# A change to a kernel

A Trainium2 kernel in Tile. Each change is traced through the code before it is run; then its result is given, and at the end why.

## The inputs

From the reference program:

~~~python
D_MODEL = 1024
BATCH = 1
SEQ = 512
DEPTH = 2
CHUNK = 64
N_EVEN = (DEPTH + 1) // 2
N_ODD = DEPTH // 2
EPS = 1e-6
POOL_WINDOWS = (2, 4, 8, 16)
POOL_GROUP = D_MODEL // 8
POOL_WIDTH = POOL_GROUP * len(POOL_WINDOWS)
SC_WIDTH = D_MODEL // 2
SC_GROUPS = 8
CONV_WIDTH = 3
AB_IN = POOL_WIDTH + 3 * SC_WIDTH
AB_OUT = POOL_WIDTH + SC_WIDTH
GLA_HEADS = 4
GLA_DK = D_MODEL // 2
GLA_DV = D_MODEL
GLA_HK = GLA_DK // GLA_HEADS
GLA_HV = GLA_DV // GLA_HEADS
GLA_RANK = 16
GLA_TAU = 16.0
GLA_IN = 2 * GLA_DK + 2 * GLA_DV + GLA_RANK
D_FF = 2816
kernel_name = "hybrid_pool_shortconv_gla_convffn"
_drawn_inputs = setup_inputs
def setup_inputs(seed: int = 0) -> dict:
    key = jax.random.key(seed)
    ks = jax.random.split(key, 24)
    nrm = jax.random.normal
    f = jnp.float32
    return {
        "x": nrm(ks[0], (BATCH, SEQ, D_MODEL), f),
        "mix_norm": 1.0 + 0.02 * nrm(ks[1], (DEPTH, D_MODEL), f),
        "ffn_norm": 1.0 + 0.02 * nrm(ks[2], (DEPTH, D_MODEL), f),
        "ab_w_in": nrm(ks[3], (N_EVEN, D_MODEL, AB_IN), f) * D_MODEL ** -0.5,
        "pool_w": nrm(ks[4], (N_EVEN, len(POOL_WINDOWS), POOL_GROUP, POOL_GROUP), f) * POOL_GROUP ** -0.5,
        "pool_b": 0.02 * nrm(ks[5], (N_EVEN, POOL_WIDTH), f),
        "pool_scale": 1.0 + 0.02 * nrm(ks[6], (N_EVEN, POOL_WIDTH), f),
        "sc_conv_w": nrm(ks[7], (N_EVEN, CONV_WIDTH, SC_WIDTH), f) * CONV_WIDTH ** -0.5,
        "sc_conv_b": 0.02 * nrm(ks[8], (N_EVEN, SC_WIDTH), f),
        "ab_w_out": nrm(ks[9], (N_EVEN, AB_OUT, D_MODEL), f) * AB_OUT ** -0.5,
        "gla_w_in": nrm(ks[10], (N_ODD, D_MODEL, GLA_IN), f) * D_MODEL ** -0.5,
        "gla_w_g2": nrm(ks[11], (N_ODD, GLA_RANK, GLA_DK), f) * GLA_RANK ** -0.5,
        "gla_b_g": 0.1 * nrm(ks[12], (N_ODD, GLA_DK), f),
        "gla_norm": 1.0 + 0.02 * nrm(ks[13], (N_ODD, GLA_HV), f),
        "gla_w_out": nrm(ks[14], (N_ODD, GLA_DV, D_MODEL), f) * GLA_DV ** -0.5,
        "ffn_w_up": nrm(ks[15], (DEPTH, D_MODEL, 2 * D_FF), f) * D_MODEL ** -0.5,
        "ffn_conv_w": nrm(ks[16], (DEPTH, CONV_WIDTH, D_FF), f) * CONV_WIDTH ** -0.5,
        "ffn_conv_b": 0.02 * nrm(ks[17], (DEPTH, D_FF), f),
        "ffn_w_down": nrm(ks[18], (DEPTH, D_FF, D_MODEL), f) * D_FF ** -0.5,
        "final_norm": 1.0 + 0.02 * nrm(ks[19], (D_MODEL,), f),
    }
def setup_inputs(seed=0):
    import zlib
    import numpy as np
    out = dict(_drawn_inputs(seed))
    spreads = {}
    factors = {'ffn_norm': 2.883,
     'pool_b': 3.753,
     'pool_scale': 4.369,
     'sc_conv_b': 4.108,
     'gla_b_g': 3.266,
     'gla_norm': 6.956,
     'ffn_conv_b': 4.32,
     'final_norm': 2.848}
    for name, (base, spread) in spreads.items():
        noise = np.random.default_rng([zlib.crc32(name.encode()), seed]).standard_normal(out[name].shape)
        drawn = base * np.exp(spread * noise) if base else spread * noise
        out[name] = __import__('jax').numpy.asarray(drawn.astype(out[name].dtype))
    for name, factor in factors.items():
        out[name] = (out[name] * factor).astype(out[name].dtype)
    return out
~~~

## The kernel

This version passes the check below. Parts that the changes do not touch are left out, as marked.

~~~python
from contextlib import ExitStack
import concourse.bass as bass
import concourse.tile as tile
from concourse import mybir
from concourse._compat import with_exitstack
F32 = mybir.dt.float32
F32R = mybir.dt.float32r
I32 = mybir.dt.int32
AF = mybir.ActivationFunctionType
ALU = mybir.AluOpType
P = 128
T = 512
D = 1024
KD = D // P
DFF = 2816
NF = DFF // P
WINDOWS = (2, 4, 8, 16)
CHUNK = 64
NCH = T // CHUNK
NTT = T // P
HEADS = 4
EPS = 1e-6
VG = 1040
RANK = 16
STACK = 96
VG_COLS = (272, 256, 256, 256)
VG_K = ((3, 3, 2), (4, 4), (4, 4), (4, 4))
WBLK = 1024
WPITCH = WBLK + 64
SKEW = 19
VG_SKEW = 48
# ... lines 32 to 37 stand in the diff
TILE_ORDER = (0, 4, 1, 5, 2, 6, 3, 7)
UNIT = 1.364
MM = 0.2272
PAIR = 7 * UNIT
PLAIN = 8 * UNIT
NORM = 0.46
PE_AT = {"p1": 0, "p2": 1, "p6": 3, "p5": 5, "p7": 6, "p4": 9, "p3": 11}
LEFT = {
    "p1": ("a1", 0), "p2": ("a1", 1), "p6": ("s2", 0), "p5": ("s31p", 1), "p7": ("s31p", 0), "p4": ("a2", 1),
    "p3": ("a2", 0),
}
DOWN_SEVEN = ("p1", "p2", "p6", "p5", "p7", "p3", "p4")
PE_AT_FIRST = {"p1": 0, "p2": 1, "p3": 2, "p6": 3, "p5": 4, "p7": 7, "p4": 9}
PE_AT_LAST = {"p1": 0, "p2": 1, "p6": 3, "p5": 5, "p7": 6, "p3": 7, "p4": 8}
NPLAIN = NF - KD
DOWN_K = (7, 7)
DOWN_AT = (0, 7)
NDOWN = 6
QUEUED = range(0)
COLS = {}
_n = 0
for _name, _w in (
    ("mix0", 8), ("mix1", 8), ("ffn0", 8), ("ffn1", 8), ("fin", 8),
    ("pool_b", 4), ("pool_scale", 4), ("sc_w", 12), ("sc_b", 4),
    ("b_g", 4), ("gnorm", 2),
    ("fw0", 66), ("fw1", 66), ("fb0", 22), ("fb1", 22),
):
    COLS[_name] = _n
# ... lines 66 to 72 stand in the diff
    big = ctx.enter_context(tc.tile_pool(name="big", bufs=NBIG))
    wp = ctx.enter_context(tc.tile_pool(name="wp", bufs=3))
    wsp = ctx.enter_context(tc.tile_pool(name="wsp", bufs=4))
    hp = ctx.enter_context(tc.tile_pool(name="hp", bufs=2))
    sp = ctx.enter_context(tc.tile_pool(name="sp", bufs=2))
    ps = ctx.enter_context(tc.tile_pool(name="ps", bufs=8, space=bass.MemoryType.PSUM))
    def slot(dt=F32, name="s"):
        return big.tile([P, T], dt, tag="s", name=name)
    stage = {}
    def open_stage(name, bufs=NSIDE):
        if "stack" in stage:
            stage["stack"].close()
        stage["stack"] = ctx.enter_context(ExitStack())
        stage[name] = stage["stack"].enter_context(tc.tile_pool(name=name, bufs=bufs))
    def side(dt=F32, name="s"):
        return stage["side"].tile([P, T], dt, tag="s", name=name)
    open_stage("side")
    def half(name):
        return hp.tile([P, H], F32, tag="h", name=name)
    def bank(name="ps"):
        return ps.tile([P, T], F32, tag="ps", name=name)
    xall = cp.tile([P, KD * T], F32, tag="x", name="xall")
    x3 = xall.rearrange("p (k t) -> p k t", k=KD)
    x = [xall[:, k * T : (k + 1) * T] for k in range(KD)]
    xh = [cp.tile([P, T], F32R, tag=f"xh{k}", name=f"xh{k}") for k in range(KD)]
    xl = [cp.tile([P, T], F32R, tag=f"xl{k}", name=f"xl{k}") for k in range(KD)]
    colt = cp.tile([P, NCOLS], F32, tag="cols", name="colt")
# ... lines 100 to 130 stand in the diff
    ones_r = cp.tile([P, P], F32R, tag="ones_r", name="ones_r")
    V.tensor_copy(ones_r, ones)
    sp.tile([P, 48], F32, tag="gap", name="gap", bufs=1)
    warm_in = sp.tile([P, 1], F32, tag="warm", name="warm_in", bufs=1)
    S.activation(warm_in, ones[:, 0:1], AF.Abs_reciprocal_sqrt)
    warm = ps.tile([P, T], F32, tag="ps", name="warm")
    def warm_up(n):
        for i in range(n):
            PE.matmul(warm[:, :P], ones, ones, start=True, stop=True)
    warm_up(9)
    eps_t = cp.tile([P, 1], F32, tag="eps", name="eps_t")
    V.memset(eps_t, EPS)
    half3 = cp.tile([P, 1], F32, tag="half3", name="half3")
    V.memset(half3, 1.5)
    ident = cp.tile([P, P], F32, tag="ident", name="ident")
    G.memset(ident, 1.0)
    G.affine_select(ident, ident, [[-1, P]], ALU.is_equal, 0.0, base=0, channel_multiplier=1)
    inv = cp.tile([P, 16], F32, tag="inv", name="inv")
    for t in range(16):
        G.memset(inv[:, t : t + 1], 1.0 / (t + 1))
    def f32(ap):
        return ap.bitcast(F32)
    def split(hi, lo, src):
        S.activation(hi, src, AF.Copy)
        V.tensor_tensor(lo, src, f32(hi), ALU.subtract)
    def down_blocks():
# ... lines 157 to 163 stand in the diff
                yield w_ab[b], KD, P
        for j in TILE_ORDER:
            yield w_abo[j], KD, P
        for l in range(2):
            for j, k0, kt in down_blocks():
                yield w_dn[l, j, :, k0 * P : (k0 + kt) * P], kt, P, SKEW * (l == 1 and j == KD - 1)
            if l == 0:
                off = 0
                for n, ks in zip(VG_COLS, VG_K):
                    for kt in ks:
                        yield w_vg[:, off : off + kt * n], kt, n, VG_SKEW
                        off += kt * n
                for i in range(8):
                    yield w_r[i], KD, P
                for j in TILE_ORDER:
                    yield w_go[j], KD, P
    NBLOCKS = sum(1 for _ in weight_order())
    order = weight_order()
    ready = []
    loads = []
    fetched = [0]
    def fetch_steps():
        src, kt, n, *skew = next(order)
        fetched[0] += 1
        m = kt * n
        h0 = skew[0] if skew else 0
        raw = wp.tile([P, WBLK], F32, tag="raw", name="raw")[:, :m]
        loads.append(nc.sync.dma_start(raw, src).ins)
        parts = []
        def high():
            parts.append(wsp.tile([P, WPITCH], F32R, tag="hi", name="hi")[:, h0 : h0 + m])
            S.activation(parts[0], raw, AF.Copy)
        def low():
            parts.append(wsp.tile([P, WPITCH], F32R, tag="lo", name="lo")[:, h0 : h0 + m])
            V.tensor_tensor(parts[1], raw, f32(parts[0]), ALU.subtract)
            ready.append([t.rearrange("p (k n) -> p k n", k=kt) for t in parts])
        return high, low
    def fetch():
        high, low = fetch_steps()
        high()
        low()
    def ensure(n):
        while fetched[0] < n:
            fetch()
    def weights():
        while len(ready) <= AHEAD and fetched[0] < NBLOCKS:
            fetch()
        return ready.pop(0)
    pending = []
    done = [0]
    def after(n, fn):
        pending.append((done[0] + n, fn))
    def tick():
        done[0] += 1
        due = [p for p in pending if p[0] <= done[0]]
        for p in due:
            pending.remove(p)
        for p in due:
            p[1]()
    def accumulate(out, wh, wl, ah, al, first=True, last=True, step=None, cut=0, loose=False):
        n = len(ah)
        if cut:
            accumulate(out, wh, wl, ah[:cut], al[:cut], first, False)
            accumulate(out, wh[:, cut:, :], wl[:, cut:, :], ah[cut:], al[cut:], False, last)
            return
        for i, (w, a) in enumerate(((wh, ah), (wh, al), (wl, ah))):
            for k in range(n):
                PE.matmul(
                    out, w[:, k, :], a[k], start=first and i == 0 and k == 0, stop=last and i == 2 and k == n - 1,
# ... lines 233 to 236 left out
    def project(rhs_h, rhs_l, fl, advance=True, cut=0):
        h, l = weights()
        o = bank(fl)
# ... lines 240 to 243 left out
    def pre_split(k, gname):
        done = S.activation(xh[k], x[k], AF.Copy, scale=col(gname, k))
        V.scalar_tensor_tensor(xl[k], x[k], col(gname, k), f32(xh[k]), ALU.mult, ALU.subtract)
        return done.ins
    def square_acc(k, acc, ts=slice(0, T)):
        if k == 0 and ts.start == 0:
            S.activation(acc[:, ts], x[0][:, ts], AF.Square)
            return
        sq = slot(name="sq")
        S.activation(sq[:, ts], x[k][:, ts], AF.Square)
        V.tensor_tensor(acc[:, ts], acc[:, ts], sq[:, ts], ALU.add)
# ... lines 255 to 265 left out
    def norm_wide(acc, width, name="rs"):
# ... lines 267 to 269 left out
        def totals():
            b.append(bank("ss"))
            PE.matmul(b[0], ones_r, ah, start=True, stop=False)
            PE.matmul(b[0], ones_r, al, start=False, stop=True)
        return rs, (
            lambda: S.activation(ah, acc, AF.Copy),
            lambda: V.tensor_tensor(al, acc, f32(ah), ALU.subtract),
# ... lines 277 to 283 left out
    def spread_small(y, n):
        b = bank("bc")[:, : n * P]
        for c in range(n):
            PE.matmul(
# ... lines 288 to 290 left out
    def sums(acc, c0=0, n=NTT):
        b = bank("ss")
        for c in range(n):
            PE.matmul(b[:, c : c + 1], acc[:, (c0 + c) * P : (c0 + c + 1) * P], ones[:, 0:1], start=True, stop=True)
        return b
    def norm_rows(acc, first, second):
        y4 = sp.tile([P, NTT], F32, tag="y4", name="y4")
        rs = slot(name="rs")
        after(first, lambda: rsqrt_small(y4, sums(acc)[:, :NTT], NTT, D))
        after(second, lambda: S.activation(rs, spread_small(y4, NTT), AF.Copy))
        return y4, rs
    def conv_steps(u, wname, bname, j, nj):
        acc = []
        def tap(i):
            if i == 0:
                acc.append(slot(name="cacc"))
                S.activation(acc[0], u, AF.Identity, bias=col(bname, j), scale=col(wname, 2 * nj + j))
            else:
                a = acc[0][:, i:]
                V.scalar_tensor_tensor(a, u[:, : T - i], col(wname, (2 - i) * nj + j), a, ALU.mult, ALU.add)
            return acc[0]
# ... lines 312 to 319 left out
    lo_t, hi_t = slice(0, H), slice(H, T)
    k1, k2 = range(HK), range(HK, KD)
    def mix_parts(i, gname, minus_gain):
# ... lines 323 to 326 left out
        def first_sum():
# ... lines 328 to 331 left out
            V.tensor_tensor(m["t"][0][:, lo_t], xg[:, lo_t], xg[:, hi_t], ALU.subtract)
        def sums():
# ... lines 334 to 339 left out
            V.scalar_tensor_tensor(ta[:, hi_t], x2[:, hi_t], gain, xg[:, hi_t], ALU.mult, ALU.subtract)
# ... lines 341 to 345 left out
        def low():
            parts = {}
            for n in (1, 0):
                lo = slot(F32R, "tl")
                V.tensor_tensor(lo, m["t"][n], f32(m["h"][n]), ALU.subtract)
# ... lines 351 to 353 left out
    def operands(mixed):
        def of_x(ks, ts):
            return [xh[k][:, ts] for k in ks], [xl[k][:, ts] for k in ks]
# ... lines 357 to 364 left out
    def at(t, fn):
        events.append((t, len(events), fn))
    planned = (mybir.EngineType.PE, mybir.EngineType.DVE, mybir.EngineType.Activation)
    tail = {}
    def run_plan():
        steps = sorted(events, key=lambda e: e[:2])
        events.clear()
        with tc.manual_schedule(engines=set(planned)):
            for n, (_, _, fn) in enumerate(steps):
# ... lines 374 to 387 left out
    def seven_weights(src, base, pool, sums, behind=False, lead=None, later=0.0, queued=False):
        w = {}
        def load_sum():
            s31 = w["s31"] = stage[pool].tile([P, WBLK], F32, tag="sum", name="s31", bufs=sums)
            part = src[:, None, D : D + QUARTER].broadcast_to([P, 2, QUARTER])
            nc.sync.dma_start(s31.rearrange("p (a n) -> p a n", a=2), part)
        def add_sum():
            part = src.rearrange("p (a n) -> p a n", a=4)[:, 0:4:3, :]
            with tc.issue_after(last_queued[-1]) if last_queued else ExitStack():
                G.dma_start(w["s31"].rearrange("p (a n) -> p a n", a=2), part, accum_op=ALU.add)
            last_queued.clear()
        def load_left():
            w["raw", 0] = wp.tile([P, WBLK], F32, tag="raw", name="raw")
            nc.sync.dma_start(w["raw", 0], src[:, :D])
        def load_right():
            w["raw", 1] = wp.tile([P, WBLK], F32, tag="raw", name="raw")
            nc.sync.dma_start(w["raw", 1][:, QUARTER:], src[:, D + QUARTER :])
        def tiles(kind, wide):
            if wide:
                return wsp.tile([P, WPITCH], F32R, tag=kind, name=kind)[:, SKEW : SKEW + WBLK]
            tag, bufs = "s" + kind[0], 2 if pool == "up" else 1
            return stage[pool].tile([P, T + 64], F32R, tag=tag, name=tag, bufs=bufs)[:, SKEW : SKEW + T]
        def high(name, src, wide=True):
            h = tiles("hi", wide)
            S.activation(h, src(), AF.Copy)
            w[name] = (h, src)
        def low(name, wide=True):
            h, src = w[name]
            lo = tiles("lo", wide)
            V.tensor_tensor(lo, src(), f32(h), ALU.subtract)
            w[name] = (h, lo)
        def queued_low(name):
            h, src = w[name]
            lo = tiles("lo", True)
            S.activation(lo, f32(h), AF.Copy, scale=-1.0)
            last_queued.append(G.dma_start(lo, src(), accum_op=ALU.add).ins)
            w[name] = (h, lo)
        def s2_sum():
            s2 = w["raw", 1][:, :QUARTER]
            V.scalar_tensor_tensor(
                s2, w["s31"][:, QUARTER:], -1.0, w["raw", 0][:, :QUARTER], ALU.mult, ALU.subtract
            )
        def s4_sum():
            s2 = w["raw", 1][:, :QUARTER]
            V.tensor_tensor(s2, w["raw", 0][:, QUARTER:], s2, ALU.subtract)
# ... lines 433 to 437 left out
        steps = (
            (lambda: high("a1", lambda: w["raw", 0])), (lambda: low("a1")), (lambda: high("s31p", lambda: w["s31"])),
            s2_sum, (lambda: high("s2", lambda: w["raw", 1][:, :QUARTER], False)), (lambda: low("s2", False)),
            s4_sum, (lambda: high("a2", lambda: w["raw", 1])), (lambda: (queued_low if queued else low)("s31p")), (lambda: low("a2")),
        )
        when = (-6.75, -4.35, -2.7, -2.4, -1.65, -0.95, -0.3, 1.55, 1.5, 3.3)
        if pool == "up":
            when = (*when[:7], *((2.2, 1.5, 4.4) if lead is not None else (0.4, 1.5, 3.3)))
        if pool == "gla":
            when = (*when[:7], 4.4, 1.5, 5.3)
        if lead is not None and lead < 2:
            when = ((-9.5, -7.6, 2.6, -8.3, -7.0, -6.0, -5.3, -4.5, 4.3, -2.6), (-3.9, -1.9, -1.2, -2.4, -1.65, -0.95, -0.3, 2.4, 1.5, 4.6))[lead]
        if queued:
            when = (*when[:2], -3.7, *when[3:8], -2.6, when[9])
        at(base - (18.0 if lead == 0 else 15.4), load_left)
        at(base - (13.0 if lead == 0 else 9.7), load_right)
        for n, (t, step) in enumerate(zip(when, steps)):
            at(base + t + ((0, 0, 1.2, 1.2, 0.6, 0.6)[lead or 0] if 3 <= n <= 6 else later if n == 0 else 0.0), step)
        return w
    def seven_product(w, b, ops, name, out, first, ts, only=None, low_last=False):
        if out not in b:
            b[out] = bank("st" + out)
        piece, side = LEFT[name]
        ks = [slice(side * QUARTER + k * P, side * QUARTER + (k + 1) * P) for k in range(HK)]
        h, lo = w[piece]
        ah, al = ops[name]()
        for i in range(3) if only is None else (only,):
            wt, a = ((h, ah), (lo, ah), (h, al))[i] if low_last else ((h, ah), (h, al), (lo, ah))[i]
            for k in range(HK):
                PE.matmul(
                    b[out][:, ts], wt[:, ks[k]], a[k],
                    start=first and i == 0 and k == 0, stop=i == 2 and k == HK - 1,
# ... lines 470 to 475 left out
    def mix_out(name, gname, acc, lead, fetched):
# ... lines 477 to 481 left out
        def part(n, ks, first, last):
            if first:
                o[n] = (bank(name), *ready.pop(0))
            out, h, lo = o[n]
            accumulate(out, h[:, ks, :], lo[:, ks, :], y_h[ks], y_l[ks], first, last, loose=True)
        for ks, first in ((slice(0, 6), True), (slice(6, KD), False)):
            for n in range(lead):
                at(t, lambda n=n, ks=ks, first=first: part(n, ks, first, not first))
                t += 3 * (ks.stop - ks.start) * MM
                ends[n] = t
        for n in range(lead, KD):
            at(t, lambda n=n: part(n, slice(0, KD), True, True))
# ... lines 494 to 500 left out
        def outputs(n, j, e):
            def low():
                V.scalar_tensor_tensor(xl[j], x[j], col(gname, j), f32(xh[j]), ALU.mult, ALU.subtract)
            def square():
                sq[n] = acc if n == 0 else slot(name="sq")
                S.activation(sq[n], x[j], AF.Square)
                if 0 < n < KD - 1 and n != 2:
                    G.dma_start(acc if n % 2 else sq[2], sq[n], accum_op=ALU.add)
            def add_square():
                V.tensor_tensor(acc, acc, sq[2], ALU.add)
                V.tensor_tensor(acc, acc, sq[n], ALU.add)
            at(e + 0.1, lambda: V.tensor_tensor(x[j], o[n][0], x[j], ALU.add))
            at(e + 0.9, lambda: S.activation(xh[j], x[j], AF.Copy, scale=col(gname, j)))
# ... lines 514 to 529 left out
        for n, j in enumerate(TILE_ORDER):
            outputs(n, j, ends[n])
        return mixed
    def ffn(l, acc, mixed, finish, ahead, halves_last=False):
        rs, norm = norm_wide(acc, D)
# ... lines 535 to 548 left out
        def seven(j, base):
            b, q = {}, {}
            w = seven_weights(w_up[l, j], base, "up", 3, j <= 3, j if j < 6 else None, 0.8 if j in (2, 6, 7) else 0.0, j in QUEUED)
# ... lines 552 to 563 left out
            def u_high():
                q["u"] = slot(name="u")
                V.scalar_tensor_tensor(q["u"][:, hi_t], b["yz"][:, hi_t], -1.0, q["k3"], ALU.mult, ALU.subtract)
            def u_scaled():
                V.tensor_tensor(q["u"], q["u"], rs, ALU.mult)
            for name, out, first, ts in (
                ("p1", "x", True, lo_t), ("p2", "yz", True, lo_t), ("p6", "x", False, lo_t), ("p5", "yz", False, hi_t),
                ("p7", "x", False, lo_t), ("p4", "x", False, lo_t), ("p3", "yz", False, hi_t),
            ):
                apart = j in (0, NF - 1)
                if apart and name == "p3":
                    out, first = "w", True
                when = PE_AT_FIRST if j == 0 else PE_AT_LAST if j == NF - 1 else PE_AT
                t = base + when[name] * UNIT + (NORM if j == 0 and when[name] > 4 else 0.0)
                for i in range(3) if j == 0 and name in ("p2", "p3") else (None,):
                    wait = 1.5 * UNIT if (name, i) == ("p2", 2) else (i or 0) * UNIT / 3
                    at(t + wait, lambda a=(name, out, first, ts, i, j == 0 and name in ("p2", "p3")): product(*a))
# ... lines 581 to 585 left out
            after = base + PAIR + (NORM + 1.6 if j == 0 else NORM + 0.5 if j == 1 else 0.0)
            at(after + 4.1, lambda: S.activation(q["u"][:, lo_t], b["x"][:, :H], AF.Copy, scale=-1.0))
            at(after + 4.5, u_scaled)
            conv_at(j, after, q)
            at(after + 10.4, lambda: V.tensor_tensor(q["k"], b["yz"], q["k"], ALU.add))
            if apart:
                hi_k = lambda: q["k"][:, hi_t]
                at(after + 10.5, lambda: V.tensor_tensor(hi_k(), b["w"][:, hi_t], hi_k(), ALU.add))
            at(after + 12.3, lambda: V.tensor_tensor(q["a"], q["k"], q["a"], ALU.mult))
        mh, ml = [], []
        def split_m():
            j = len(mh)
            pool = stage["dn"] if j < NDOWN // 2 else big
            mh.append(pool.tile([P, T], F32R, tag="s", name="mh"))
            ml.append(pool.tile([P, T], F32R, tag="s", name="ml"))
            split(mh[j], ml[j], ms[j])
        mixed_m = {}
        def mix_m(i, t):
# ... lines 604 to 614 left out
            def sums():
                m1, m2 = ms[NPLAIN + i], ms[NPLAIN + HK + i]
                V.tensor_tensor(m1[:, lo_t], m1[:, lo_t], m1[:, hi_t], ALU.subtract)
                V.tensor_tensor(m1[:, hi_t], m2[:, hi_t], m1[:, hi_t], ALU.subtract)
                V.tensor_tensor(m2[:, hi_t], m1[:, lo_t], m2[:, hi_t], ALU.add)
                V.tensor_tensor(m2[:, lo_t], m2[:, hi_t], m2[:, lo_t], ALU.subtract)
            def ta_part():
                split(xh[i], xl[i], ms[NPLAIN + i])
                mixed_m["p5", i] = xh[i][:, lo_t], xl[i][:, lo_t]
                mixed_m["p7", i] = xh[i][:, hi_t], xl[i][:, hi_t]
            def tb_part():
                h, lo = xh[HK + i], xl[HK + i]
# ... lines 627 to 634 left out
        for t, part in zip((5.9, 6.3, 7.99 * UNIT, 11.5, 12.0, 12.7, 13.4, 14.1), norm):
            at(t, part)
# ... lines 637 to 652 left out
        def down(j, k0, kt):
            h, lo = ready.pop(0)
            first = j not in o
            if j not in o:
                o[j] = bank("dn")
            accumulate(o[j], h, lo, mh[k0 : k0 + kt], ml[k0 : k0 + kt], first, k0 + kt == NPLAIN, loose=True)
        def down_half(half, k0, kt):
            if half == 0:
                late[k0] = ready.pop(0)
            h, lo = late[k0]
            ts = slice(half * H, half * H + H)
            if k0 == 0:
                o["half"] = bank("dn")
            accumulate(
                o["half"][:, :H], h, lo,
                [m[:, ts] for m in mh[k0 : k0 + kt]], [m[:, ts] for m in ml[k0 : k0 + kt]],
                k0 == 0, k0 + kt == NPLAIN, step=tick,
            )
        def down_seven(p, base):
            w = seven_weights(w_ds[l, p], base, "dn", 2)
            b, q = {}, {}
            def product(name):
# ... lines 675 to 678 left out
                out, first, ts = {
# ... lines 680 to 683 left out
                seven_product(w, b, ops, name, out, first, ts)
# ... lines 685 to 690 left out
            for n, name in enumerate(DOWN_SEVEN):
# ... lines 692 to 699 left out
        def add_x(j, out, ts=slice(0, T)):
            V.tensor_tensor(out, out, rs[:, ts], ALU.mult)
            V.tensor_tensor(x[j][:, ts], out, x[j][:, ts], ALU.add)
        def add_left(p):
            kk = parts[p]["kk"]
            V.tensor_tensor(kk, o[2 * p], kk, ALU.add)
            add_x(2 * p, kk)
        def add_right(p):
            uu = parts[p]["uu"]
            V.tensor_tensor(uu, o[2 * p + 1], uu, ALU.subtract)
            add_x(2 * p + 1, uu)
        def early_right(p):
            j = 2 * p + 1
            q = parts[p]
            V.tensor_tensor(q["uu"], q["uu"], rs, ALU.mult)
            V.tensor_tensor(x[j], x[j], q["uu"], ALU.subtract)
        t = base + 9 * UNIT
        blocks = list(down_blocks())
        parts = {}
        def plain_down(j):
            nonlocal t
            while blocks and (blocks[0][0] == j or (j == 0 and blocks[0][0] < 4)):
                jj, k0, kt = blocks.pop(0)
                first = t < base + 9.5 * UNIT
                block(t - 16.0, t - (9.3 if first else 6.0), t - (7.0 if first else 4.5))
                if halves_last and jj == KD - 1:
                    at(t, lambda a=(0, k0, kt): down_half(*a))
                    t += 1.5 * kt * MM
                else:
                    at(t, lambda a=(jj, k0, kt): down(*a))
                    t += 3 * kt * MM
        def sevens(p):
            nonlocal t
            parts[p] = down_seven(p, t)
            t += 7 * UNIT
        def done_left(p):
            at(t + 0.3, lambda: add_left(p))
            at(t + 2.3, lambda: finish(2 * p))
        def done_right(p, t):
            at(t, lambda: add_right(p))
            at(t + 2.4, lambda: finish(2 * p + 1))
        plain_down(0)
        for p in range(HK):
            sevens(p)
            done_left(p)
            if p < HK - 1:
                done_right(p, t + 3 * NPLAIN * MM + 0.3)
            elif halves_last:
                at(t + 0.5, lambda: early_right(p))
            else:
                for j in range(KD - 2):
                    at(t + 0.5 + 1.5 * j, lambda j=j: pre_split(j, "mix1"))
            plain_down(HK + p)
        if halves_last:
            at(t, lambda: add_x(KD - 1, o["half"][:, :H], lo_t))
            at(t, lambda: finish(KD - 1, 0))
            for k0, kt in zip(DOWN_AT, DOWN_K):
                at(t, lambda a=(1, k0, kt): down_half(*a))
                t += 1.5 * kt * MM
            at(t, lambda: add_x(KD - 1, o["half"][:, :H], hi_t))
            at(t, lambda: finish(KD - 1, 1))
        else:
            done_right(HK - 1, t + 0.3)
        for i in range(ahead):
# ... lines 764 to 804 stand in the diff
    rs, norm = norm_wide(acc, D)
    for step in norm[:2]:
        step()
# ... lines 808 to 814 stand in the diff
        cur, sh = u, 1
        while sh < win:
            nxt = slot(name="pt")
            S.activation(nxt[:, :sh], cur[:, :sh], AF.Copy)
            V.tensor_tensor(nxt[:, sh:], cur[:, sh:], cur[:, : T - sh], ALU.add)
            cur, sh = nxt, sh * 2
        p = side(name="pp")
        V.scalar_tensor_tensor(p, cur, 1.0 / win, u, ALU.mult, ALU.subtract)
        V.tensor_tensor(p[:, :win], cur[:, :win], inv[:, :win], ALU.mult)
        V.tensor_tensor(p[:, :win], p[:, :win], u[:, :win], ALU.subtract)
        ph = side(F32R, "ph")
        pl = side(F32R, "pl")
        split(ph, pl, p)
        after(3 + 2 * g, lambda: pool_back(g, ph, pl))
    def pool_back(g, ph, pl):
        o = bank("po")
        PE.matmul(o, pw_h[:, g, :], ph, start=True, stop=False)
        PE.matmul(o, pw_h[:, g, :], pl, start=False, stop=False)
        PE.matmul(o, pw_l[:, g, :], ph, start=False, stop=True)
        ya = slot(name="ya")
        V.tensor_scalar(ya, o, col("pool_b", g), col("pool_scale", g), ALU.add, ALU.mult)
        split(y_h[g], y_l[g], ya)
# ... lines 837 to 843 stand in the diff
    pw_l = pw_l.rearrange("p (k n) -> p k n", k=4)
    for g, win in enumerate(WINDOWS):
        pool_front(g, win, pus[g])
    for j in range(4):
        pc = project(xh, xl, "pc")
        px = project(xh, xl, "px")
        c = scaled(pc, rs, "u")
        d = scaled(px, rs, "v")
        V.tensor_tensor(c, c, d, ALU.mult)
        a = conv3(c, "sc_w", "sc_b", j, 4)
        pb = project(xh, xl, "pb")
        b = scaled(pb, rs, "v")
        V.tensor_tensor(b, b, a, ALU.mult)
        split(y_h[4 + j], y_l[4 + j], b)
    acc = slot(name="acc")
    open_stage("up")
    mixed = mix_out("abo", "ffn0", acc, 1, 1)
    total = []
    def down_out(j):
        if not total:
            total.append(slot(name="acc"))
        if j >= KD - 2:
            pre_split(j, "mix1")
        square_acc(j, total[0])
    ffn(0, acc, mixed, down_out, 2)
    acc = total[0]
    starts = slot(name="starts")
    G.memset(starts, 1.0)
    for c in range(NCH):
        G.memset(starts[:, c * CHUNK : c * CHUNK + 1], 0.0)
    maskf = slot(name="maskf")
    G.memset(maskf, 1.0)
    mask3 = maskf.rearrange("p (a c) -> p a c", a=NTT)
    G.affine_select(mask3, mask3, [[0, NTT], [1, P]], ALU.is_ge, 0.0, base=0, channel_multiplier=-1)
    mask = slot(I32, "mask")
    att_t = [slot(name="att") for i in range(2)]
    for i in range(2):
        G.memset(att_t[i], 0.0)
    open_stage("gla")
    def v_tile(c):
        return slot(name="vt") if c == NTT - 1 else stage["gla"].tile([P, T], F32, tag="v", name="vt", bufs=NSIDE - 2)
    vtok = [[v_tile(c) for _ in range(2)] for c in range(NTT)]
    gl = [sp.tile([P, STACK], F32, tag="gl", name="gl", bufs=4) for _ in range(NTT)]
    for c in range(NTT):
        G.memset(gl[c], 0.0)
    def vcols(c, a, n):
        return vtok[c][a // T][:, a % T : a % T + n]
    y4 = sp.tile([P, NTT], F32, tag="y4", name="y4")
    rs = slot(name="rs")
    g2_raw = slot(name="g2")[:STACK, :]
    nc.sync.dma_start(g2_raw, w_g2)
    g2 = slot(F32R, "g2s")[:STACK, :]
    glT = slot(F32R, "glT")[:STACK, :]
    heads = [{} for _ in range(HEADS)]
    sil = [None] * 8
    y_h, y_l = [None] * 8, [None] * 8
    def g2_split():
        S.activation(g2, g2_raw, AF.Copy)
        V.tensor_tensor(g2[64:STACK, :], g2_raw[64:STACK, :], f32(g2[64:STACK, :]), ALU.subtract)
    def low_rank():
        gb = bank("glT")
        for c in range(NTT):
            PE.transpose(gb[:STACK, c * P : (c + 1) * P], gl[c], ident)
        S.activation(glT, gb[:STACK, :], AF.Copy)
        V.tensor_tensor(glT[32:64, :], gb[32:64, :], f32(glT[32:64, :]), ALU.subtract)
    def gate_logits(h):
        zb = bank("z")
        PE.matmul(zb, g2[:, h * P : (h + 1) * P], glT, start=True, stop=True)
# ... lines 912 to 922 left out
    def log_gate3(h):
        e, z = heads[h].pop("e"), heads[h].pop("z")
        V.scalar_tensor_tensor(z, z, 0.0, e, ALU.min, ALU.subtract)
        bc = heads[h]["bc"] = slot(name="bc")
        V.tensor_tensor_scan(bc, starts, z, 0.0, ALU.mult, ALU.add)
    def decays(h):
# ... lines 929 to 931 left out
        V.tensor_tensor(
# ... lines 933 to 935 left out
            ALU.subtract,
# ... lines 937 to 946 left out
    def v_chunk(b, n, k0, kt):
        if k0 == 0:
            v_banks[b] = [bank(f"vg{c}") for c in range(NTT)]
        o = v_banks[b]
        h, lo = ready.pop(0)
        for c in range(NTT):
            cs = slice(c * P, (c + 1) * P)
            for k in range(kt):
                kk = k0 + k
                PE.matmul(o[c][:, :n], xh[kk][:, cs], h[:, k, :], start=kk == 0, stop=False)
                PE.matmul(o[c][:, :n], xl[kk][:, cs], h[:, k, :], start=False, stop=False)
                PE.matmul(o[c][:, :n], xh[kk][:, cs], lo[:, k, :], start=False, stop=kk == KD - 1)
# ... lines 959 to 990 left out
    def scores(h):
        q = heads[h]
        ab = q["ab"] = bank("att")
        for p in range(NTT):
            both = slice(p * P, (p + 1) * P)
            PE.matmul(ab[:, both], q["k"][:, both], q["q"][:, both], start=True, stop=True)
        for p in range(NTT):
            both = slice(p * P, (p + 1) * P)
            od = slice(p * P + CHUNK, (p + 1) * P)
            PE.matmul(ab[:, od], q["ka"][:, both], q["q"][:, od], start=True, stop=True)
        tb = q["tb"] = bank("kot")
        for p in range(NTT - 1):
            cs = slice(p * P, (p + 1) * P)
            PE.transpose(tb[:, cs], q["kb"][:, cs], ident)
# ... lines 1005 to 1012 left out
    def kv(h):
        q = heads[h]
        kvb = [bank("kv") for _ in range(2)]
        q["kv"] = [kvb[p // 2][:, (p % 2) * 256 : (p % 2) * 256 + 256] for p in range(NTT - 1)]
        for p in range(NTT - 1):
            PE.matmul(
# ... lines 1019 to 1027 left out
    def outputs(h):
# ... lines 1029 to 1031 left out
        for e in range(2):
            o = bank("o")
            for p in range(NTT):
                cs = slice(p * P, (p + 1) * P)
                PE.matmul(o[:, cs], vcols(p, h * 256 + e * P, P), att[:, cs], start=True, stop=p == 0)
                if p:
                    PE.matmul(o[:, cs], q["st"][p][:, e * P : (e + 1) * P], q["q2"][:, cs], start=False, stop=True)
            q["o"].append(o)
    def squares_of(h, t):
        q = heads[h]
        def raw():
# ... lines 1043 to 1048 left out
        at(t, raw)
# ... lines 1050 to 1053 left out
    def out_norm(h, t):
        q = heads[h]
        late = 13.0 if h == 0 else 0.0
        for step, after in zip(range(3, 8), (0.0, 0.7, 1.4, 2.2, 3.0 + late)):
            at(t + after, lambda step=step: q["norm"][step]())
        def scale(e):
            q.setdefault("y", []).append(slot(name="y"))
# ... lines 1061 to 1063 left out
    def out_gate(h, e, t):
# ... lines 1065 to 1071 left out
        def low():
            y_l[i] = slot(F32R, "yl")
            V.tensor_tensor(y_l[i], heads[h]["y"][e], f32(y_h[i]), ALU.subtract)
# ... lines 1075 to 1090 left out
    def next_block(lead=13.0, high=8.0, low=6.6):
        block(t - lead, t - high, t - low)
# ... lines 1093 to 1098 left out
    first = True
    for b, (n, ks) in enumerate(zip(VG_COLS, VG_K)):
        k0 = 0
        for i, kt in enumerate(ks):
            if b or i > 1:
                next_block()
            then(kt * 12 * n * 0.000443, lambda b=b, n=n, k0=k0, kt=kt: v_chunk(b, n, k0, kt))
            k0 += kt
            if b == 0 and i == 1:
                then(0.9, lambda: rsqrt_small(y4, sums(acc)[:, :NTT], NTT, D))
# ... lines 1109 to 1125 left out
    def project_into(name, key, store, between, split_at):
        q = {}
        def part(i):
            if i == 0:
                q["o"] = (bank(name), *ready.pop(0))
            o, h, lo = q["o"]
            w, a = ((h, xh), (h, xl), (lo, xh))[i // 2]
            for k in (k1, k2)[i % 2]:
                PE.matmul(o, w[:, k, :], a[k], start=i == 0 and k == 0, stop=k == KD - 1 and i == 5, skip_group_check=True)
# ... lines 1135 to 1137 left out
        for i in range(6):
            then(HK * MM, lambda i=i: part(i))
# ... lines 1140 to 1143 left out
    def queries_keys(h):
        nonlocal t
        w = seven_weights(w_qk[h], t, "gla", 2)
        b, q = {}, {}
        def product(name):
            if not qk_ops:
                qk_ops.update(operands(mixed))
            out, first, ts = {
# ... lines 1152 to 1155 left out
            seven_product(w, b, qk_ops, name, out, first, ts)
# ... lines 1157 to 1170 left out
        for n, name in enumerate(DOWN_SEVEN):
# ... lines 1172 to 1245 left out
    acc = slot(name="acc")
# ... lines 1247 to 1249 left out
    mixed = mix_out("go", "ffn1", acc, 2, 2)
    squares = []
    def last(j, half=None):
        if not squares:
            squares.append(slot(name="acc"))
        acc = squares[0]
        ts = slice(0, T) if half is None else slice(half * 256, half * 256 + 256)
        if half is None:
            square_acc(j, acc)
# ... lines 1259 to 1264 left out
        def one(between=None):
            b = bank("ss")
            for i, t in enumerate((acc[:, ts], sq)):
                for c in range(2):
                    PE.matmul(
                        b[:, c : c + 1], t[:, c * P : (c + 1) * P], ones[:, 0:1],
                        start=i == 0 and c == 0, stop=i == 1, skip_group_check=True,
                    )
            rsqrt_small(y2, b[:, :2], 2, D, between)
        def two():
            return ts, spread_small(y2, 2)
        if half:
            scale_out(*spread[0], (0, 2))
            one(lambda: scale_out(*spread[0], (4,)))
            scale_out(*spread[0], (6,))
            scale_out(*two(), range(0, KD, 2))
        else:
            after(2, one)
            after(4, lambda: spread.append(two()))
    spread = []
    def scale_out(ts, b, ks):
        for k in ks:
            o3 = x3[:, k : k + 2, ts]
            if k < KD - 2:
                V.tensor_tensor(o3, o3, b[:, None, :].broadcast_to([P, 2, 256]), ALU.mult)
            else:
                for i in range(2):
                    V.scalar_tensor_tensor(
                        x[k + i][:, ts], x[k + i][:, ts], col("fin", k + i), b, ALU.mult, ALU.mult
                    )
            (nc.scalar if k % 4 and ts.start else nc.sync).dma_start(
                outT[k * P : (k + 2) * P, ts].rearrange("(a p) t -> p a t", p=P), o3
            )
    ffn(1, acc, mixed, last, 0, True)
_OUTS = [((D, T), "float32")]
def _blocks(w, n):
    k = w.shape[0] // P
    b = w.shape[1] // n
    return w.reshape(k, P, b, n).transpose(2, 1, 0, 3).reshape(b, P, k * n)
def kernel(**inputs):
    import numpy as np
    import concourse.bacc as _bacc
    from concourse.bass_utils import run_bass_kernel_spmd as _run
    a = {k: np.asarray(v) for k, v in inputs.items()}
    def chunks(v):
        return v.reshape(-1, P).T
    cols = np.concatenate(
        [chunks(a["mix_norm"][0]), chunks(a["mix_norm"][1]), chunks(a["ffn_norm"][0]), chunks(a["ffn_norm"][1]),
         chunks(a["final_norm"]), chunks(a["pool_b"][0]), chunks(a["pool_scale"][0]),
         chunks(a["sc_conv_w"][0]), chunks(a["sc_conv_b"][0]), chunks(a["gla_b_g"][0]), chunks(a["gla_norm"][0]),
         chunks(a["ffn_conv_w"][0]), chunks(a["ffn_conv_w"][1]), chunks(a["ffn_conv_b"][0]), chunks(a["ffn_conv_b"][1])],
        axis=1,
    )
    gw = a["gla_w_in"][0]
    vg = np.concatenate([gw[:, 1024:1280], gw[:, 3072:3088], gw[:, 1280:2048]], axis=1).reshape(KD, P, VG)
    parts, c0 = [], 0
    for n, ks in zip(VG_COLS, VG_K):
        k0 = 0
        for kt in ks:
            parts.append(vg[k0 : k0 + kt, :, c0 : c0 + n].transpose(1, 0, 2).reshape(P, kt * n))
            k0 += kt
        c0 += n
    g2 = np.zeros((STACK, T), a["gla_w_g2"].dtype)
    for i in range(3):
        g2[32 * i : 32 * i + RANK] = a["gla_w_g2"][0]
    up = []
    for l in range(2):
        b = _blocks(a["ffn_w_up"][l], P)
        up.append(np.concatenate([b[NF:], b[:NF]], axis=2))
# ... lines 1334 to 1339 stand in the diff
        "w_vg": np.concatenate(parts, axis=1),
        "w_qk": np.concatenate([_blocks(gw[:, :512], P), _blocks(gw[:, 512:1024], P)], axis=2),
        "w_r": _blocks(gw[:, 2048:3072], P),
        "w_g2": g2,
        "w_go": _blocks(a["gla_w_out"][0], P),
        "w_up": np.stack(up),
        "w_dn": np.stack([_blocks(a["ffn_w_down"][l][: NPLAIN * P], P) for l in range(2)]),
        "w_ds": np.stack([
            _blocks(a["ffn_w_down"][l][NPLAIN * P :], P).reshape(KD // 2, 2, P, D).transpose(0, 2, 1, 3).reshape(KD // 2, P, 2 * D)
            for l in range(2)
        ]),
    }
    nc = _bacc.Bacc("TRN2", target_bir_lowering=False, num_devices=1)
    arrays, args = {}, []
    for name, v in host.items():
        v = np.ascontiguousarray(v)
        arrays[f"in_{name}"] = v
        args.append(nc.dram_tensor(f"in_{name}", v.shape, mybir.dt.from_np(v.dtype), kind="ExternalInput").ap())
    for i, (shape, dtype) in enumerate(_OUTS):
        dt = mybir.dt.from_np(np.dtype(dtype))
        args.append(nc.dram_tensor(f"out_{i}", shape, dt, kind="ExternalOutput").ap())
    with tile.TileContext(nc) as tc:
        trunk_kernel(tc, *args)
    r = _run(nc, [arrays], core_ids=[0])
    o = r.results[0]["out_0"]
    return np.ascontiguousarray(o.T)[None]
~~~

## The check

Each version is built for the chip and then run in the instruction-level simulator with its race detector on. The run must end, and the outputs must be finite and agree with the reference within bounds. A version can fail by a data race, a semaphore race, a deadlock, NaN or inf, wrong values, a read of memory that it has not written, or a refusal by the build. The simulator fills memory that was never written with NaN and refuses most reads of bytes that still belong to an earlier tile. Tile gives a tile its slot at its first write; tiles of one tag take their slots in the order in which the code first writes them, while other ready work may be reordered; a deadlock over slots is found when the kernel is built. The race detector takes semaphore waits and drains, with what follows from them, as order. Queue order serves between TensorE's matmuls and transposes, except in the row-tile case below; on another engine it does not order a compute instruction's write after an earlier compute instruction's read, whatever the distance. It also counts as data races, when nothing orders them, two engines on one PSUM bank and 32-partition quadrant, reads included; two matmuls from different row tiles of one tiling mode into one bank and quadrant; and two Pool instructions in which different Q7 cores both read or both write the same 16 partitions, the cores being counted from each operand's start partition. A wait on an engine's compute instruction covers its earlier compute instructions. Most reads of SBUF or PSUM bytes last written under another tensor's name are refused, padding included.

## Change 1, to the kernel above

~~~diff
--- before.py
+++ after.py
@@ -32,6 +32,7 @@
 NBIG = 41
 NSIDE = 8
 AHEAD = 1
+LEAD = 3
 H = T // 2
 HK = KD // 2
 QUARTER = HK * P
@@ -66,7 +67,7 @@
     _n += _w
 NCOLS = _n
 @with_exitstack
-def trunk_kernel(ctx, tc, xT, cols, w_ab, w_pool, w_abo, w_vg, w_qk, w_r, w_g2, w_go, w_up, w_dn, w_ds, outT):
+def trunk_kernel(ctx, tc, xT, cols, w_lead, w_ab, w_pool, w_abo, w_vg, w_qk, w_r, w_g2, w_go, w_up, w_dn, w_ds, outT):
     nc = tc.nc
     V, S, G, PE = nc.vector, nc.scalar, nc.gpsimd, nc.tensor
     cp = ctx.enter_context(tc.tile_pool(name="cp", bufs=1))
@@ -100,31 +101,31 @@
     def col(name, i=0):
         c = COLS[name] + i
         return colt[:, c : c + 1]
-    lead = []
-    for g in range(2):
-        lead.append((
-            wp.tile([P, WBLK], F32, tag="raw", name="raw_lead")[:, :D],
-            wsp.tile([P, WPITCH], F32R, tag="hi", name="hi_lead")[:, :D],
-            wsp.tile([P, WPITCH], F32R, tag="lo", name="lo_lead")[:, :D],
-        ))
-    def lead_load(g, part):
-        nc.sync.dma_start(lead[g][0][:, part], w_ab[g, :, part])
+    lead = {}
+    def lead_load(k0, n):
+        m = n * LEAD * P
+        lead[k0] = (
+            wp.tile([P, WBLK], F32, tag="raw", name="raw_lead")[:, :m],
+            wsp.tile([P, WPITCH], F32R, tag="hi", name="hi_lead")[:, :m],
+            wsp.tile([P, WPITCH], F32R, tag="lo", name="lo_lead")[:, :m],
+        )
+        if k0:
+            nc.sync.dma_start(lead[k0][0], w_lead[:, k0 * LEAD * P : k0 * LEAD * P + m])
+    def lead_part(k0, first, n):
+        return slice((first - k0) * LEAD * P, (first - k0 + n) * LEAD * P)
     def x_load(k):
         nc.sync.dma_start(x[k], xT[k * P : (k + 1) * P, :])
-    head, middle, rest = slice(0, 2 * P), slice(2 * P, 5 * P), slice(5 * P, D)
     x_load(0)
     nc.scalar.dma_start(colt, cols)
-    lead_load(0, head)
-    lead_load(1, head)
-    x_load(1)
-    lead_load(0, middle)
-    x_load(2)
-    lead_load(1, middle)
-    x_load(3)
-    lead_load(0, rest)
-    lead_load(1, rest)
-    for k in range(4, KD):
-        x_load(k)
+    lead_load(0, 2)
+    for k in range(2):
+        nc.sync.dma_start(lead[0][0][:, lead_part(0, k, 1)], w_lead[:, k * LEAD * P : (k + 1) * LEAD * P])
+        x_load(k + 1)
+    for k0 in (2, 4):
+        lead_load(k0, 2)
+        x_load(k0 + 1)
+        x_load(k0 + 2)
+    x_load(KD - 1)
     cp.tile([P, 40], F32, tag="gap", name="gap")
     ones = cp.tile([P, P], F32, tag="ones", name="ones")
     V.memset(ones, 1.0)
@@ -157,7 +158,7 @@
         yield from ((j, k0, kt) for k0, kt in zip(DOWN_AT, DOWN_K) for j in range(4))
         yield from ((j, k0, kt) for j in range(4, KD) for k0, kt in zip(DOWN_AT, DOWN_K))
     def weight_order():
-        for g in range(2, 4):
+        for g in range(LEAD, 4):
             yield w_ab[g], KD, P
         for j in range(4):
             for b in (8 + j, 12 + j, 4 + j):
@@ -764,41 +765,41 @@
             block(t - 8.0 + 2 * i, t - 6.0 + 2.5 * i, t - 4.5 + 2.5 * i)
         run_plan()
     acc = slot(name="acc")
-    def lead_split(g, part):
-        raw, hi, lo = lead[g]
+    def lead_split(k0, part=slice(None)):
+        raw, hi, lo = lead[k0]
         split(hi[:, part], lo[:, part], raw[:, part])
-    pus = [bank("pu") for g in range(2)]
+    pus = [bank("pu") for g in range(LEAD)]
     def lead_products(k):
-        ks = slice(k * P, (k + 1) * P)
-        for w, a in ((1, xh), (2, xh), (1, xl)):
-            for g in range(2):
-                PE.matmul(pus[g], lead[g][w][:, ks], a[k], start=k == 0 and w == 1 and a is xh, stop=k == KD - 1 and a is xl)
+        w = lead[k - k % 2]
+        for n, (i, a) in enumerate(((1, xh), (2, xh), (1, xl))):
+            for g in range(LEAD):
+                c = (k % 2 * LEAD + g) * P
+                PE.matmul(pus[g], w[i][:, c : c + P], a[k], start=k == 0 and n == 0, stop=k == KD - 1 and n == 2)
     with tc.manual_schedule(engines=set(planned)):
         raw, hi, lo = lead[0]
-        V.tensor_copy(hi[:, head], raw[:, head])
-        V.tensor_tensor(lo[:, head], raw[:, head], f32(hi[:, head]), ALU.subtract)
+        own = lead_part(0, 0, 1)
+        V.tensor_copy(hi[:, own], raw[:, own])
+        V.tensor_tensor(lo[:, own], raw[:, own], f32(hi[:, own]), ALU.subtract)
         pre_split(0, "mix0")
-        lead_split(1, head)
         lead_products(0)
-        warm_up(2)
+        lead_split(0, lead_part(0, 1, 1))
         pre_split(1, "mix0")
         lead_products(1)
-        lead_split(0, middle)
         pre_split(2, "mix0")
-        lead_split(1, middle)
+        lead_split(2)
         lead_products(2)
-        pre_split(3, "mix0")
-        lead_split(0, rest)
-        lead_products(3)
-        pre_split(4, "mix0")
-        lead_split(1, rest)
-        lead_products(4)
-        for k in range(5, KD):
+        for k in range(3, KD):
             last_split = pre_split(k, "mix0")
+            if k == 3:
+                lead_split(4)
+            if k == 5:
+                lead_load(6, 2)
+                lead_split(6)
             lead_products(k)
+            square_acc(k - 3, acc)
     ensure(1)
     with tc.issue_after(last_split):
-        for k in range(KD):
+        for k in range(KD - 3, KD):
             square_acc(k, acc)
     y_h = [slot(F32R, "yh") for _ in range(8)]
     y_l = [slot(F32R, "yl") for _ in range(8)]
@@ -808,7 +809,7 @@
     def first_norm():
         for step in norm[2:]:
             step()
-    after(2, first_norm)
+    after(1, first_norm)
     def pool_front(g, win, pu):
         u = slot(name="pu")
         V.tensor_tensor(u, pu, rs, ALU.mult)
@@ -837,7 +838,7 @@
     pw_raw = wp.tile([P, WBLK], F32, tag="raw", name="raw_pw")[:, : 4 * P]
     pw_h, pw_l = side(F32R, "pwh"), side(F32R, "pwl")
     nc.sync.dma_start(pw_raw, w_pool)
-    for g in range(2, 4):
+    for g in range(LEAD, 4):
         pus.append(project(xh, xl, "pu"))
     split(pw_h, pw_l, pw_raw)
     pw_h = pw_h.rearrange("p (k n) -> p k n", k=4)
@@ -1334,6 +1335,7 @@
     host = {
         "xT": a["x"][0].T,
         "cols": cols,
+        "w_lead": _blocks(a["ab_w_in"][0], P)[:LEAD].reshape(LEAD, P, KD, P).transpose(1, 2, 0, 3).reshape(P, KD * LEAD * P),
         "w_ab": _blocks(a["ab_w_in"][0], P),
         "w_pool": a["pool_w"][0].transpose(1, 0, 2).reshape(P, 4 * P),
         "w_abo": _blocks(a["ab_w_out"][0], P),
~~~

### Trace

1. The diff in order.
   - A constant `LEAD = 3`.
   - A new argument `w_lead` between `cols` and `w_ab`.
   - The preload becomes a dict of raw/hi/lo tiles keyed by k0. Each tile holds two k-chunks of three column groups (tags "raw", "hi", "lo"), and the DMA order on sync is new.
   - `weight_order` starts at g = LEAD.
   - The products go to three PSUM banks. The splits move, `warm_up(2)` goes, a fourth load sits inside the manual schedule, and five of the squares move into it.
   - `after(2, first_norm)` becomes `after(1, ...)`.
   - The project loop runs only g = 3.
   - The host adds `w_lead`.

2. Host layout. `_blocks(...)[:LEAD]` is [3, 128, 1024] with free index k*128+n. Reshape to (3,128,8,128), then transpose(1,2,0,3), gives [128, 8, 3, 128], flattened to 3072 columns with index k*384 + g*128 + n. The dict order xT, cols, w_lead, w_ab equals the signature order, since `args` is filled in dict order and the output comes last.

3. Loads.
   - `lead_load(0, 2)`: m = 768, which fits 1024; `if k0:` is false, so no DMA goes out there. Are these bytes ever written? The loop writes `lead_part(0, 0, 1)` = 0:384 from source 0:384, and `lead_part(0, 1, 1)` = 384:768 from 384:768. All 768 are covered.
   - k0=2 reads source 768:1536, k0=4 reads 1536:2304, k0=6 reads 2304:3072, the exact end.
   - x loads: 0; then 1, 2; then 3, 4 and 5, 6; then 7. Each of the eight appears once.

4. Which columns does each product read? `w = lead[k - k % 2]`, `c = (k % 2 * LEAD + g) * P`.
   - k=0: lead[0], c = 0, 128, 256. These lie in `own` = 0:384, whose hi and lo the two V instructions write first.
   - k=1: c = 384, 512, 640. `lead_split(0, lead_part(0, 1, 1))` stands before `lead_products(1)`.
   - k=2, 3: lead[2], split before `lead_products(2)`.
   - k=4, 5: lead[4], split in the k==3 trip.
   - k=6, 7: lead[6], loaded and split in the k==5 trip.
   - The last slice ends at 640+128 = 768 = m. No unwritten byte is touched, and no KeyError arises.

5. Arithmetic. The triples are hi·xh, lo·xh, hi·xl, the same three terms as before. Start is set only at k=0, n=0, once for each g, and each g has its own bank. So no `first_mm` clears another group's bits, the hazard the Trainium skill's PSUM page warns of. Stop comes at k=7, n=2. The operands are 128 partitions by 128 and 128 by 512 in F32R; the hi and lo tiles are F32R and are written by ACT Copy or V. One bank holds 512 fp32, so each output fits.

6. Slots of "raw", bufs=3. Lead 0, 2, 4 fill them; lead 6 is the fourth and must take a freed slot. Can its DMA overwrite bytes still being read, or can the wait be circular? The readers of lead[0] raw are the V copy and subtract of `own`, then the ACT copy and V subtract of chunk 1. All of them stand before the k==5 trip and need only early DMAs. The loads ahead on the sync queue write x tiles and other raw slots that wait for nothing late. The DMA waits for those readers through Tile's release, and `lead_split(6)` waits for the DMA. In the ACT and DVE manual order nothing before `lead_split(6)` depends on lead 6. No cycle. Sync is not in `planned`, the same situation as `load_left` inside `run_plan`.

7. "hi" and "lo", bufs=4: lead 0, 2, 4, 6 take one slot each. The g=3 block in `ensure(1)` takes the slot of lead[0], whose last PE readers are `lead_products(1)`. Its raw takes the slot of lead[2], read only by `lead_split(2)`. Next comes `pw_raw`, then the second fetch inside the project; both reuse raw slots whose readers (splits of lead 4, 6) precede. The first-write order is the code order. That closes too.

8. Squares. Trips k=3..7 do `square_acc(k - 3, acc)`, that is 0, 1, 2, 3, 4; the later loop does 5, 6, 7. Index 0 initialises acc with the plain Square before any add. The `sq` slots come from big with 41 slots, and little else is live there yet. x[0..4] are loaded, having been used by `pre_split`. The ACT-to-V handoff through `sq` and acc is tracked by Tile. `last_split` is the k=7 ACT instruction, defined on leaving the loop.

9. Blocks and ticks. `weight_order` yields one w_ab block (3) before the j loop, and one project consumes it; `NBLOCKS` is counted from the same generator. `ready` is 1 after `ensure(1)`, `weights()` fetches to 2 and pops to 1, the same steady state. Is rs written before `pool_front` reads it? The project tick lies in lines 240 to 243, left out. The old code had two projects with `after(2, ...)`, matching one tick each; now one project with `after(1, ...)` fires at done=1, before `pool_front`. With the old 2 it would not have. The `pool_back` delays are relative to done, so they fall due at 4, 6, 8, 10 out of 13 ticks, where it was 5, 7, 9, 11 out of 14. All precede `mix_out`, with the same distance to the pc/px/pb projects, so the side-pool rotation over 8 slots keeps its pattern.

10. PSUM: three `pu` banks plus one from project is four, as before (2+2), plus "ss". The warm bank is now last written by `warm_up(9)` and is never read in the printed lines. Dropping `warm_up(2)` removes no wait; on the chip it touches only PE clock warmth. `pus` has four entries for `WINDOWS`.

11. Partial-tile dependency: the DMA to raw[384:768] runs beside V reading raw[0:384]; the bytes are disjoint. Likewise hi[384:768] is written while PE reads hi[0:384]. The VectorE inputs in the changed lines all start at partition 0, so the different-quadrant hazard in the Trainium skill's VectorE page does not arise there. The new DMAs are plain HWDGE fp32 with contiguous rows, far below the descriptor limit. SBUF totals do not change, since every tile keeps its tag and width.

12. Weighing. No fault came out. The riskiest new access is the lead[6] DMA into the slot of lead[0] raw in the middle of the manual schedule; what closes it is that `lead_split(0, lead_part(0, 1, 1))`, the last reader, stands before `lead_products(1)`. The unseen tick line is the remaining doubt, and the constant was lowered together with the project count. The forecast is a pass.

Verdict before the run: it passes the check (chance of passing: 90 in 100).

### Result

The version passed the check.

## Why change 1 passed

A near version read memory that it had not written, or went out of bounds:

~~~text
RuntimeError: Attempt to read data for sbuf tensor xall_79 (id: 6) accessed memory that's uninitialized
~~~

From that version to this one:

~~~diff
--- before.py
+++ after.py
@@ -126,4 +126,5 @@
         x_load(k0 + 1)
         x_load(k0 + 2)
+    x_load(KD - 1)
     cp.tile([P, 40], F32, tag="gap", name="gap")
     ones = cp.tile([P, P], F32, tag="ones", name="ones")
@@ -796,7 +797,8 @@
                 lead_split(6)
             lead_products(k)
+            square_acc(k - 3, acc)
     ensure(1)
     with tc.issue_after(last_split):
-        for k in range(KD):
+        for k in range(KD - 3, KD):
             square_acc(k, acc)
     y_h = [slot(F32R, "yh") for _ in range(8)]
@@ -808,5 +810,5 @@
         for step in norm[2:]:
             step()
-    after(2, first_norm)
+    after(1, first_norm)
     def pool_front(g, win, pu):
         u = slot(name="pu")
~~~

The easiest break was the x load order. `for k in range(2)` with `x_load(k + 1)` brings chunks 1 and 2. The loop over `for k0 in (2, 4)` brings 3, 4, 5 and 6. With `x_load(0)`, seven of the eight chunks arrive, so `x_load(KD - 1)` alone writes `x[7]`. The near version lacked that line, and its run ended on a read of uninitialized `xall_79`. The message gives no offset, but every other chunk has a load. The first reader in code order is likely `pre_split(7, "mix0")`, whose Copy reads `x[k]`.

The rule comes from the code and the check: for most reads, as for those of `x` here, each byte needs a writer before its first read. The passing kernel before the change loaded 4 to 7 in `for k in range(4, KD)`, which protected it.

The other two differing places do not fit the message. Without the moved squares, `range(KD)` still covers all chunks. `after(2, first_norm)` would leave `rs` unwritten when `pool_front(0, ...)` reads it, if each project ticks once, but that concerns a slot tile, not `xall`; its separate effect is not run.

The moved squares take 0 to 4 in trips 3 to 7, and the later loop takes 5, 6 and 7. Lead data is covered too: four tiles of 768 columns make 3072.

On a chip. No chip run of this version is shown, and a pass in the simulator leaves that open.

The trace in hindsight. The forecast was right. Step 3 decided it: it listed the x loads and found each of the eight once, which is exactly what the near version broke. Steps 4, 6 and 8 also hold on recount: the last slice ends at 768, the fourth raw tile reuses the slot of lead[0], and the squares cover 0 to 7. Step 9 rested on the left-out tick lines and said so; its account of `after(1, first_norm)` agrees with the pass, though the old value was not run alone. The result settles that doubt for the checker, and likewise the slot reuse within the manual schedule. Step 12 ranked the lead[6] reuse as riskiest, ahead of the last x chunk.

To carry over. When a change interleaves loads in uneven loops, write out every chunk index the loops load and compare the list with every index the consumers read, the last one included.
